# A change to a kernel

A Trainium2 kernel in raw Bass. Each change is traced through the code before it is run; then its result is given, and at the end why.

## The inputs

From the reference program:

~~~python
D_MODEL = 1024
BATCH = 1
SEQ = 512
DEPTH = 1
N_FOURIER_GROUPS = 4
FOURIER_GROUP_DIM = 128
FOURIER_WIDTH = N_FOURIER_GROUPS * FOURIER_GROUP_DIM
DIL_PATTERNS = ((128, 1), (512, 4), (2048, 16))
N_DIL_GROUPS = 3
HEADS_PER_DIL_GROUP = 4
DIL_HEAD_DIM = 64
DIL_HEADS = N_DIL_GROUPS * HEADS_PER_DIL_GROUP
DIL_WIDTH = DIL_HEADS * DIL_HEAD_DIM
DIL_OUT_WIDTH = HEADS_PER_DIL_GROUP * DIL_HEAD_DIM
MEM_LEN = 256
MEM_HEADS = 4
MEM_HEAD_DIM = 128
MEM_WIDTH = MEM_HEADS * MEM_HEAD_DIM
N_BRANCHES = 3
COL_A_END = FOURIER_WIDTH
COL_B_END = COL_A_END + 3 * DIL_WIDTH
COL_C_END = COL_B_END + MEM_WIDTH
COL_TOTAL = COL_C_END + N_BRANCHES * D_MODEL
REL_BUCKETS = 32
REL_MAX_DIST = 1024
PEER_HEADS = 8
PEER_KEYS = 128
PEER_EXPERTS = PEER_KEYS * PEER_KEYS
PEER_QUERY_DIM = 128
PEER_HALF = PEER_QUERY_DIM // 2
PEER_TOPK = 16
PEER_CHUNK = 128
ALPHA = (2.0 * DEPTH) ** 0.25
BETA = (8.0 * DEPTH) ** -0.25
LN_EPS = 1e-5
NEG_INF = -1e30
_drawn_inputs = setup_inputs
def setup_inputs(seed: int = 0) -> dict:
    key = jax.random.key(seed)
    ks = jax.random.split(key, 24)
    f32 = jnp.float32
    def nrm(k, shape, scale):
        return jax.random.normal(k, shape, f32) * scale
    return {
        "x": nrm(ks[0], (BATCH, SEQ, D_MODEL), 1.0),
        "mem": nrm(ks[1], (BATCH, MEM_LEN, D_MODEL), 1.0),
        "rel_bias": nrm(ks[2], (REL_BUCKETS, DIL_HEADS), 0.5),
        "ln0_g": 1.0 + nrm(ks[3], (D_MODEL,), 0.02),
        "ln0_b": nrm(ks[4], (D_MODEL,), 0.02),
        "w_in": nrm(ks[5], (DEPTH, D_MODEL, COL_TOTAL), D_MODEL ** -0.5),
        "b_in": nrm(ks[6], (DEPTH, COL_TOTAL), 0.02),
        "w_a": nrm(ks[7], (DEPTH, FOURIER_WIDTH, D_MODEL), FOURIER_WIDTH ** -0.5),
        "w_b": nrm(ks[8], (DEPTH, DIL_OUT_WIDTH, D_MODEL), DIL_OUT_WIDTH ** -0.5),
        "w_c": nrm(ks[9], (DEPTH, MEM_WIDTH, D_MODEL), MEM_WIDTH ** -0.5),
        "w_mem_kv": nrm(ks[10], (DEPTH, D_MODEL, 2 * MEM_WIDTH), D_MODEL ** -0.5),
        "w_o": nrm(ks[11], (DEPTH, D_MODEL, D_MODEL), BETA * D_MODEL ** -0.5),
        "ln1_g": 1.0 + nrm(ks[12], (DEPTH, D_MODEL), 0.02),
        "ln1_b": nrm(ks[13], (DEPTH, D_MODEL), 0.02),
        "w_pq": nrm(ks[14], (DEPTH, D_MODEL, PEER_HEADS * PEER_QUERY_DIM), D_MODEL ** -0.5),
        "sub_keys1": nrm(ks[15], (DEPTH, PEER_KEYS, PEER_HALF), PEER_HALF ** -0.5),
        "sub_keys2": nrm(ks[16], (DEPTH, PEER_KEYS, PEER_HALF), PEER_HALF ** -0.5),
        "u_tab": nrm(ks[17], (DEPTH, PEER_EXPERTS, D_MODEL), D_MODEL ** -0.5),
        "v_tab": nrm(ks[18], (DEPTH, PEER_EXPERTS, D_MODEL), BETA),
        "ln2_g": 1.0 + nrm(ks[19], (DEPTH, D_MODEL), 0.02),
        "ln2_b": nrm(ks[20], (DEPTH, D_MODEL), 0.02),
    }
def setup_inputs(seed=0):
    import zlib
    import numpy as np
    out = dict(_drawn_inputs(seed))
    spreads = {}
    factors = {'b_in': 3.191, 'ln2_g': 2.836, 'ln2_b': 2.949}
    for name, (base, spread) in spreads.items():
        noise = np.random.default_rng([zlib.crc32(name.encode()), seed]).standard_normal(out[name].shape)
        drawn = base * np.exp(spread * noise) if base else spread * noise
        out[name] = __import__('jax').numpy.asarray(drawn.astype(out[name].dtype))
    for name, factor in factors.items():
        out[name] = (out[name] * factor).astype(out[name].dtype)
    return out
~~~

## The kernel

This version passes the check below. Parts that the changes do not touch are left out, as marked.

~~~python
from contextlib import ExitStack
import math
import numpy as np
import concourse.bass as bass
from concourse import mybir
F32 = mybir.dt.float32
F32R = mybir.dt.float32r
BF16 = mybir.dt.bfloat16
U32 = mybir.dt.uint32
I32 = mybir.dt.int32
ALU = mybir.AluOpType
ACT = mybir.ActivationFunctionType
AX = mybir.AxisListType
P = 128
D = 1024
# ... lines 16 to 20 left out
DK = D // P
# ... lines 22 to 26 left out
BUCKETS = 32
# ... lines 28 to 31 left out
BETA_CUTS = [0, 512, 1024, 1536, 1792, 2048, 2304]
BETA_GROUP = [0, 0, 0, 0, 1, 2]
SCALE_B = HD ** -0.5
SCALE_C = 128 ** -0.5
ALPHA = 2.0 ** 0.25
EPS = 1e-5
RSQRT_GUESS = float(0x5F3759DF)
HEADS = 8
# ... lines 40 to 46 stand in the diff
DN = len(DENSE) * HEADS
GN = len(GATHER) * HEADS
STEPS = DN + GN
ROWS = 5
TAB_RING = 3
KEY_ROWS = KEYS
CHUNKS = 2
CW = KEYS // CHUNKS
BT = 8
BATCHES = GW // BT
# ... lines 57 to 69 stand in the diff
PAIRS = TILES * DIL_HEADS
BRANCH_ORDER = [(2 * jj + i, b) for jj in range(DK // 2) for b in range(3) for i in range(2)]
BRANCH_AT = {key: n for n, key in enumerate(BRANCH_ORDER)}
SIGS = 4
# ... lines 74 to 80 stand in the diff
    return chunk_pairs(c) + X_PAIRS[c] * b // BATCHES
def v_pairs(c, i):
    return x_pairs(c, BATCHES) + V_PAIRS[c] * i // CW
class Units:
    def __init__(self):
        self.index, self.bank, self.reader, self.ordinal, self.before = {}, {}, {}, {}, {}
# ... lines 87 to 89 left out
    def add(self, key, reader, bank=None, width=1):
        if bank is None:
            bank, self.turn = self.turn, (self.turn + 1) % BANKS
        self.before[key] = {self.owner[b] for b in range(bank, bank + width)} - {None}
# ... lines 94 to 98 left out
def gate_units(g):
    gates = []
    for n in range(0, len(BRANCH_ORDER), 2):
        two = BRANCH_ORDER[n:n + 2]
        gates += [(("G", g, j, b), "act") for j, b in two] + [(("Yo", g, j, b), "dve") for j, b in two]
# ... lines 104 to 124 stand in the diff
        out.append((("S", e), "act"))
        if e == CW - 4:
            out += [(("ET", r), "dve") for r in range(GT)]
    for c in range(CHUNKS):
        out += [(("X", c, b), "dve") for b in range(BATCHES)]
        for i in range(CW):
            out.append((("V", c * CW + i), None))
            if c + 1 < CHUNKS:
                out.append((("S", (c + 1) * CW + i), "act"))
# ... lines 134 to 180 left out
    for key, reader in tail[EARLY_GATES:]:
        u.add(key, reader)
    u.before["y"] = {u.owner[b] for b in range(2, 6)} - {None}
    for key, reader in dense_units():
# ... lines 185 to 213 left out
    for key, _ in tail_units():
# ... lines 215 to 219 left out
    for i, (key, last) in enumerate(c):
# ... lines 221 to 225 left out
def build(nc, x, mem, rel_bias, ln0_g, ln0_b, w_in, b_in, w_a, w_b, w_c, w_mem_kv, w_o,
# ... lines 227 to 236 left out
    with ctx:
# ... lines 238 to 246 left out
        hT_low = parts_at("hT_low", 90, 16, DK)
        w_high = [[parts_at(f"w_high{kb}", kb, 4, 4) for kb in halves]
                  for halves in ((66, 70), (130, 134), (84, 152), (60, 156))]
        w_low = [parts_at(f"w_low{slot}", kb, 8, DK) for slot, kb in enumerate((40, 48, 162, 170))]
        arena = sb("arena", [P, 186 * K])
        def at(kb, size):
            return arena[:, kb * K:(kb + size) * K]
        h = at(0, 16).rearrange("p (r d) -> p r d", r=TILES)
        hT = at(16, 16).rearrange("p (k s) -> p k s", k=DK)
        gains = at(32, 8).rearrange("p (a d) -> p a d", a=2)
        slot01 = at(40, 16).rearrange("p (s k n) -> p s k n", s=2, k=DK)
        o_0 = at(56, 5).rearrange("p (k s) -> p k s", k=10)
        merged = at(66, 12).rearrange("p (k s) -> p k s", k=DK)
        sig = at(78, 6).rearrange("p (b s) -> p b s", b=SIGS)
        part = at(84, 3).rearrange("p (b s) -> p b s", b=2)
        qT = at(61, 3).rearrange("p (b s) -> p b s", b=2)
        scores = [at(170, 16).rearrange("p (s k) -> p s k", s=GN), at(88, 16).rearrange("p (s k) -> p s k", s=DN)]
        u_ring = at(104, 4 * ROWS).rearrange("p (j d) -> p j d", j=ROWS)
        v_ring = at(124, 4 * ROWS).rearrange("p (j d) -> p j d", j=ROWS)
        ut_ring = at(144, 4 * TAB_RING).rearrange("p (j k e) -> p j k e", j=TAB_RING, k=DK)
        vt_ring = at(156, 4 * TAB_RING).rearrange("p (j d) -> p j d", j=TAB_RING)
        acts = at(40, 64).rearrange("p (e t) -> p e t", e=CW)
        y_acc = hT[:, :, 0:P]
        onehots = arena[:, 8 * K:16 * K].bitcast(BF16)
        hot2 = onehots[:, 0:2 * BT * KEYS].rearrange("p (b e t) -> p b e t", b=2, t=BT)
        hot1 = onehots[:, 2 * BT * KEYS:2 * BT * KEYS + BT * CW].rearrange("p (e t) -> p e t", t=BT)
        hot_at = 2 * BT * KEYS + BT * CW
        hotg_0 = onehots[:, hot_at:hot_at + 3 * BT * CW].rearrange("p (i e t) -> p i e t", i=3, t=BT)
        slot23 = at(162, 16).rearrange("p (s k n) -> p s k n", s=2, k=DK)
        o_1 = at(146, 15).rearrange("p (k s) -> p k s", k=10)
        zT = at(106, 32).rearrange("p (t s) -> p t s", t=16)
        kT = at(138, 4).rearrange("p (t s) -> p t s", t=4)
        vm = at(142, 4).rearrange("p (m n) -> p m n", m=2)
        v_sb = at(94, 12).rearrange("p (r n) -> p r n", r=TILES)
        B0 = DIL_HEADS * TABLES * P
        bias = arena[:, 66 * K:66 * K + B0].rearrange("p (h j m) -> p h j m", h=DIL_HEADS, j=TABLES)
        prob = at(84, 8).rearrange("p (b k) -> p b k", b=2)
        probT = at(178, 8).rearrange("p (b j q) -> p b j q", b=2, j=8)
        zaT = at(66, 8).rearrange("p (g s) -> p g s", g=4)
        pq = at(74, 16).rearrange("p (r g c) -> p r g c", r=TILES, g=4)
        cos_t = arena[:, 106 * K:106 * K + TILES * EVEN].rearrange("p (r n) -> p r n", r=TILES)
        sin_t = arena[:, 111 * K:111 * K + TILES * ODD].rearrange("p (r n) -> p r n", r=TILES)
        memT = zT[:, 8:12, :].rearrange("p a (b m) -> p (a b) m", m=MEM)
        mem_sb = zT[:, 12:16, :].rearrange("p (m a) b -> p m (a b)", m=2)
# ... lines 291 to 297 stand in the diff
        KK = sb("KK", [P, 2 * P])
        bT = sb("bT", [P, 50])
        early = sb("early", [P, 768 + 256 + 128 + 128 + 12])
        v_bias, chan = early[:, 0:768], early[:, 768:1024]
        keys, b_rows = early[:, 1024:1152], early[0:50, 1152:1280]
        relb = early[0:BUCKETS, 1280:1292]
# ... lines 304 to 308 left out
        s12b = early[:, 0:256]
        cand = early[:, 256:512].rearrange("p (a b) -> p a b", a=TOPK)
        candb = early[:, 512:768].rearrange("p (a b) -> p a b", a=TOPK)
        pick = early[:, 768:1280].rearrange("p (x k a) -> p x k a", x=2, k=TOPK)
        v12, i12 = sb("v12", [P, 2, TOPK]), sb("i12", [P, 2, TOPK], U32)
        best, pos = sb("best", [P, STEPS, TOPK]), sb("pos", [P, TOPK], U32)
        ab = sb("ab", [P, 2, TOPK], U32)
        iota_f, iota_u = sb("iota_f", [P, TOPK]), sb("iota_u", [P, TOPK], U32)
        iota_x = sb("iota_x", [P, KEYS, BT], BF16)
        e12 = sb("e12", [P, 2, TOPK])
        keys_of = sb("keys_of", [P, 2, DN, TOPK])
        experts = sb("experts", [P, GN, TOPK], U32)
        neg_max = sb("neg_max", [P, STEPS])
        gate, gate_sum = sb("gate", [P, STEPS, TOPK]), sb("gate_sum", [P, STEPS])
        gate_inv = sb("gate_inv", [P, STEPS])
        dots, act, coef = sb("dots", [P, 2, TOPK]), sb("act", [P, 2, TOPK]), sb("coef", [P, 2, TOPK])
        keyT = sb("keyT", [P, 2, GW], BF16)
        gateT = at(168, 2).bitcast(BF16)[:, 0:3 * GW].rearrange("p (i t) -> p i t", i=3)
        rest = early[:, 256:512].rearrange("p (i t) -> p i t", i=2)
        hotg_1 = sb("hotg_1", [P, 3, CW, BT], BF16)
# ... lines 329 to 340 left out
        h0_ready, h1_ready = sem("h0_ready"), sem("h1_ready")
# ... lines 342 to 355 left out
        def bank(key, lo=0, hi=512):
            return ps[:, units.bank[key], lo:hi]
        def two_banks(key, lo, hi):
            b = units.bank[key]
            return ps[:, b:b + 2, :].rearrange("p a b -> p (a b)")[:, lo:hi]
        def wait_full(eng, key):
            eng.wait_ge(full, units.index[key] + 1)
        def wait_done(eng, key):
# ... lines 364 to 371 stand in the diff
            g, i = divmod(s, DN)
            return scores[g][:, i, :]
        def landed_at(n):
            return 16 * (n // ROWS + 1)
# ... lines 376 to 384 left out
        def _(sp):
            row = lambda a: a.rearrange("(a n) -> a n", a=1).broadcast_to([P, D])
            sp.dma_start(mem_sb, mem[0].rearrange("(m p) d -> p m d", p=P)).then_inc(mem_in, 16)
            def load(i):
                key, _, slot, before, _ = chunks[i]
                what, n = key[0:2]
                if before is not None:
                    wait_full(sp, before)
                dst = slot01[:, slot] if slot < 2 else slot23[:, slot - 2]
                cols = slice(n * CHUNK, (n + 1) * CHUNK)
                w = {"kv": w_mem_kv, "in": w_in, "a": w_a, "b": w_b, "c": w_c, "o": w_o, "pq": w_pq}[what][0]
                sp.dma_start(dst[:, 0:w.shape[0] // P, :], w.rearrange("(k p) n -> p k n", p=P)[:, :, cols]
                             ).then_inc(ring_in[slot], 16)
            load(0)
            for r in range(TILES):
                sp.dma_start(h[:, r, :], x_rows[r]).then_inc(x_in, 16)
            for i in range(1, 5):
                load(i)
            wait_full(sp, ("beta", 5))
            sp.dma_start(cos_t, c_cos.rearrange("(r p) s -> p r s", p=P)).then_inc(fourier_in, 16)
            sp.dma_start(sin_t, c_sin.rearrange("(r p) s -> p r s", p=P)).then_inc(fourier_in, 16)
            for i in range(5, 8):
                load(i)
            sp.wait_ge(beta_out, 16)
            sp.dma_start(beta_copies, beta_dram.unsqueeze(1).broadcast_to([DIL_HEADS * TABLES, P, DELTAS])
# ... lines 410 to 412 left out
            wait_full(sp, ("z", 2 * QK[-1] + 1))
            sp.wait_ge(beta_copied, 16)
            sp.dma_start(bias.rearrange("p h j m -> p (h j) m"),
                         bass.AP(tensor=beta_copies.tensor, offset=P - 1,
                                 ap=[[DELTAS - 1, P], [P * DELTAS, DIL_HEADS * TABLES], [1, P]])
# ... lines 418 to 424 stand in the diff
                sp.dma_start(ut_ring[:, e % TAB_RING], u_cols[e]).then_inc(ut_landed[e % TAB_RING], 16)
            def v_table(e):
                if e >= TAB_RING:
                    sp.wait_ge(vt_used, e - TAB_RING + 1)
                sp.dma_start(vt_ring[:, e % TAB_RING, :], v_tab[0, e * KEYS:(e + 1) * KEYS, :]
                             ).then_inc(vt_landed[e % TAB_RING], 16)
            for e in range(TAB_RING):
                u_table(e)
            sp.wait_ge(h1_ready, TILES)
# ... lines 434 to 440 stand in the diff
                u_table(e)
            for e in range(TAB_RING, KEYS):
                v_table(e)
                if CW + e < KEYS:
                    u_table(CW + e)
            sp.wait_ge(u_used, GN * TOPK)
            sp.wait_ge(h_out, 16)
            sp.dma_start(h_back, h_kept.rearrange("p (r d) -> p r d", r=GT)).then_inc(h_in, 16)
            for n, t in enumerate(GATHER):
                sp.wait_ge(out_ready, n + 1)
                sp.dma_start(out_rows[t], h[:, t, :]).then_inc(out_stored, 16)
            for n, t in enumerate(DENSE):
                sp.wait_ge(out_ready, GT + n + 1)
                sp.dma_start(out_rows[t], h_back[:, n, :]).then_inc(out_stored, 16)
            sp.wait_ge(out_stored, 16 * TILES)
        @block.gpsimd
        def _(pool):
# ... lines 458 to 460 left out
            nc.gpsimd.iota(iota_w, [[1, KEYS], [0, BT]], base=0, channel_multiplier=0).then_inc(consts, 1)
# ... lines 462 to 507 left out
        def _(pe):
# ... lines 509 to 515 left out
            def mm(dst, lhsT, rhs, start, stop):
                return nc.tensor.matmul(dst, lhsT, rhs, start=start, stop=stop, skip_group_check=True)
            def product(key, dst, pairs):
                begin(key)
                for n, (lhsT, rhs) in enumerate(pairs):
                    last = mm(dst, lhsT, rhs, n == 0, n == len(pairs) - 1)
                last.then_inc(full, 1)
            def transposes(key, srcs):
                begin(key)
                for n, src in enumerate(srcs):
                    last = nc.tensor.transpose(bank(key, n * P, (n + 1) * P), src, ident[:])
                last.then_inc(full, 1)
# ... lines 528 to 549 left out
            for b in range(6):
                lo, hi, g = BETA_CUTS[b], BETA_CUTS[b + 1], BETA_GROUP[b]
# ... lines 552 to 566 left out
            for r in range(TILES):
                for gg in range(2):
                    key = ("PQ", r, gg)
                    begin(key)
                    for g in range(2):
                        last = mm(bank(key, g * 256, (g + 1) * 256), zaT[:, 2 * gg + g, r * P:(r + 1) * P], chan,
                                  True, True)
                    last.then_inc(full, 1)
            wait_done(pe, ("PQ", TILES - 1, 1))
            pe.wait_ge(fourier_in, 32)
            for g in range(4):
                key = ("Y", g)
                begin(key)
                for lo, table, part_of in ((0, cos_t, pq[:, :, g, 0:P]), (EVEN, sin_t, pq[:, :, g, P:2 * P])):
                    for r in range(TILES):
                        last = mm(bank(key, lo, lo + table.shape[2]), part_of[:, r, :], table[:, r, :],
                                  r == 0, r == TILES - 1)
                last.then_inc(full, 1)
# ... lines 585 to 596 left out
            def raw_scores(i):
# ... lines 598 to 600 left out
                rows = slice(HD * (hd % 2), HD * (hd % 2) + HD)
                toks = slice(r * P, (r + 1) * P)
                mm(two_banks(key, 768, 1024), zT[:, 12 + hd, toks], kT[:, hd, :], True, True)
                mm(two_banks(key, 0, 512), zT[rows, hd // 2, toks], zT[rows, 6 + hd // 2, :], True, True)
                for g in (1, 2):
                    last = mm(two_banks(key, 384 + 128 * g, 512 + 128 * g), zT[rows, 2 * g + hd // 2, toks],
                              zT[rows, 6 + 2 * g + hd // 2, toks], True, True)
                last.then_inc(full, 1)
            def attended(i):
# ... lines 610 to 614 left out
                for j in range(6):
                    tile, g = (j, 0) if j < 4 else (r, j - 3)
                    col = g * 256 + (hd // 2) * P
                    mm(bank(key, 0, P), v_sb[:, tile, col:col + P], probT[:, i % 2, j, :], j == 0, j == 5)
                for m in range(2):
                    last = mm(bank(key, P, 2 * P), vm[:, m, hd * P:(hd + 1) * P], probT[:, i % 2, 6 + m, :],
                              m == 0, m == 1)
                last.then_inc(full, 1)
            def tail_unit(key):
                what, g = key[0:2]
                if what == "G":
                    j, b = key[2:]
                    w = chunk(chunk_of(key))
                    product(key, bank(key, 0, WIDTHS[g]), [(w[:, k, (j % 2) * P:(j % 2 + 1) * P], hT[:, k, tokens(g)])
                                                           for k in range(DK)])
                elif what == "Yo":
# ... lines 631 to 635 left out
                elif what == "WO":
                    c, r = key[2:]
                    w = chunk(chunk_of(key))
                    if (c, r) == (0, 0):
                        wait_done(pe, ("Yo", g, DK - 1, 2))
                    product(key, bank(key, 0, CHUNK), [(merged[:, k, r * P:(r + 1) * P], w[:, k, :])
# ... lines 642 to 648 stand in the diff
                    w = chunk(chunk_of(key))
                    if n == 0:
                        wait_done(pe, ("h1T", GROUPS[g][-1], 1))
# ... lines 652 to 663 stand in the diff
                    r = key[1]
                    pe.wait_ge(shares_ready, 1)
                    steps = slice(r * HEADS, (r + 1) * HEADS)
                    shares_of = slice(GN + r * HEADS, GN + (r + 1) * HEADS)
# ... lines 668 to 670 left out
            for c in range(3):
                w = chunk(("in", VV[0] + c))
                for r in range(TILES):
                    product(("v", c, r), bank(("v", c, r), 0, CHUNK),
                            [(hT[:, k, r * P:(r + 1) * P], w[:, k, :]) for k in range(DK)])
            wait_done(pe, ("v", 2, TILES - 1))
            tail = tail_units()
            for i in range(PAIRS + 1):
                if i + 1 < PAIRS:
                    raw_scores(i + 1)
                if i == PAIRS:
                    for key, _ in tail[:EARLY_GATES]:
                        tail_unit(key)
# ... lines 684 to 690 left out
            for key, _ in tail[EARLY_GATES:]:
                tail_unit(key)
            def table_dots(e):
                key = ("S", e)
                pe.wait_ge(ut_landed[e % TAB_RING], 16 * (e // TAB_RING + 1))
                product(key, bank(key, 0, GW), [(ut_ring[:, e % TAB_RING, k, :], hT[:, k, GW:2 * GW]) for k in range(DK)])
            def scatter(c, b):
# ... lines 698 to 701 left out
                for t in range(BT):
                    for i in range(3):
                        last = mm(bank(key)[:, t:BT * CW:BT], hot2[:, n % 2, :, t], hotg[n % 2][:, i, :, t],
                                  i == 0, i == 2)
                last.then_inc(full, 1)
            def table_sums(e):
                if e % CW == 0:
                    wait_done(pe, ("X", e // CW, BATCHES - 1))
                pe.wait_ge(vt_landed[e % TAB_RING], 16 * (e // TAB_RING + 1))
                for r in range(GT):
                    for half in range(2):
                        last = mm(y_ps[:, r, half * 512:(half + 1) * 512],
                                  acts[:, e % CW, r * P:(r + 1) * P],
                                  vt_ring[:, e % TAB_RING, half * 512:(half + 1) * 512], e == 0, e == KEYS - 1)
                last.then_inc(vt_used, 1)
# ... lines 717 to 732 left out
        def _(sca):
            done = emptied["act"]
            def take(key, dst, src, func=ACT.Copy, **kw):
                wait_full(sca, key)
                nc.scalar.activation(dst, src, func, **kw).then_inc(done, 1)
            for m in range(2):
                for q in range(2):
                    take(("memT", m, q), memT[:, 4 * q:4 * q + 4, m * P:(m + 1) * P], quads(bank(("memT", m, q))))
            for n in range(4):
                take(("kT", n), kT[:, n, :], bank(("kT", n), 0, MEM))
            for c in range(2):
                for m in range(2):
                    take(("vm", c, m), vm[:, m, c * CHUNK:(c + 1) * CHUNK], bank(("vm", c, m), 0, CHUNK))
            take(("bT",), bT[:], bank(("bT",), 0, 50))
            wait_done(sca, ("bT",))
            wait_done(sca, ("beta", 5))
            for r in range(TILES):
                for q in range(2):
                    take(("h0T", r, q), hT[:, 4 * q:4 * q + 4, r * P:(r + 1) * P], quads(bank(("h0T", r, q))))
            for n in range(4):
                take(("z", n), zaT[:, n, :], bank(("z", n)), ACT.Identity, bias=bT[:, n:n + 1])
            for n in list(range(4, 16)) + list(range(22, 26)):
                place = n - 4 if n < 16 else n - 10
                take(("z", n), zT[:, place, :], bank(("z", n)), ACT.Identity, bias=bT[:, n:n + 1])
            def exps(i):
                sca.wait_ge(nm_ready, i + 1)
                if i >= 2:
                    wait_full(sca, ("T1", i - 2))
# ... lines 761 to 766 left out
            for i in range(PAIRS):
                if i + 1 < PAIRS:
                    exps(i + 1)
                if i >= 2:
                    wait_full(sca, ("O", i - 2))
                take(("T0", i), probT[:, i % 2, 0:4, :], quads(bank(("T0", i))))
            def tail_unit(key):
                what, g = key[0:2]
                if what == "G":
                    j, b = key[2:]
                    at_n = BRANCH_AT[j, b]
                    if at_n >= SIGS or g >= 1:
                        wait_done(sca, ("Yo", g - (at_n < SIGS)) + BRANCH_ORDER[at_n - SIGS])
                    n = 2 * GA[0] + 8 * b + j
                    take(key, sig[:, at_n % SIGS, 0:WIDTHS[g]], bank(key, 0, WIDTHS[g]), ACT.Sigmoid, bias=bT[:, n:n + 1])
                elif what == "h1T":
                    tile, q = key[1:]
                    take(key, hT[:, 4 * q:4 * q + 4, tile * P:(tile + 1) * P], quads(bank(key)))
# ... lines 785 to 801 stand in the diff
                                     accum_out=gate_sum[:, s:s + 1]).then_inc(gate_ready, 1)
            def activate(s):
                sca.wait_ge(u_used, (s + 1) * TOPK)
                nc.scalar.activation(act[:, s % 2, :], dots[:, s % 2, :], ACT.Gelu).then_inc(act_ready, 1)
            def after_pairs(lo, hi):
                for p in range(lo, hi):
                    s, k = divmod(p, TOPK)
                    if k == TOPK - 1 and s < GN:
                        activate(s)
                    if k == TOP_AT and s + 2 < GN:
                        gates_of(s + 2)
            def table_acts(e):
                if e >= CW:
                    sca.wait_ge(vt_used, e - CW + 1)
                take(("S", e), acts[:, e % CW, :], bank(("S", e), 0, GW), ACT.Gelu)
            tail, n = tail_units(), 0
# ... lines 818 to 839 stand in the diff
                for i in range(CW):
                    if c + 1 < CHUNKS:
                        table_acts((c + 1) * CW + i)
                    after_pairs(v_pairs(c, i), v_pairs(c, i + 1))
        @block.vector
        def _(dve):
# ... lines 846 to 861 left out
            def layer_norm(x, tiles, c, landed, value, ready):
                n = len(tiles)
                at_n = slice(tiles[0], tiles[0] + n)
                for m in range(0, n, GT):
                    for i, r in enumerate(tiles[m:m + GT]):
# ... lines 867 to 869 left out
                    c.link(*[nc.vector.bn_aggr(moments[:, r, :], stats[:, i, :, :].rearrange("p a b -> p (a b)"))
                             for i, r in enumerate(tiles[m:m + GT])])
# ... lines 872 to 897 left out
            for b in range(6):
                key = ("beta", b)
                wait_full(dve, key)
                lo, hi = BETA_CUTS[b], BETA_CUTS[b + 1]
# ... lines 902 to 926 left out
            half = P // 2
            for g in range(4):
# ... lines 929 to 938 left out
                nc.vector.tensor_copy(tile_of(0)[:, 0:P:half], bank(key, ODD, EVEN)).then_inc(done, 1)
# ... lines 940 to 999 left out
            def tail_unit(key):
                what, g = key[0:2]
                wait_full(dve, key)
                if what == "Yo":
                    j, b = key[2:]
                    wait_done(dve, ("G", g, j, b))
                    n, m = BRANCH_AT[j, b], WIDTHS[g]
                    into, gated = merged[:, j, 0:m], part[:, n % 2, 0:m]
                    if b == 0:
                        nc.vector.tensor_tensor(into, sig[:, n % SIGS, 0:m], bank(key, 0, m), ALU.mult
                                                ).then_inc(done, 1)
                    else:
                        c.link(nc.vector.tensor_tensor(gated, sig[:, n % SIGS, 0:m], bank(key, 0, m), ALU.mult))
                        wait_done(dve, ("Yo", g, j, b - 1))
                        nc.vector.tensor_tensor(into, into, gated, ALU.add).then_inc(done, 1)
                elif what == "WO":
                    n, r = key[2:]
                    tile = GROUPS[g][r]
                    cols = slice(n * CHUNK, (n + 1) * CHUNK)
                    nc.vector.scalar_tensor_tensor(out=h[:, tile, cols], in0=h[:, tile, cols], scalar=ALPHA,
                                                   in1=bank(key, 0, CHUNK), op0=ALU.mult, op1=ALU.add
                                                   ).then_inc(done, 1)
                elif what == "ET":
                    r = key[1]
                    cols = slice(r * P, (r + 1) * P)
                    for x in range(2):
                        nc.vector.tensor_copy(keyT[:, x, cols], bank(key, x * P, (x + 1) * P))
                    whole = bank(key, 2 * P, 3 * P)
                    c.link(nc.vector.tensor_copy(gateT[:, 0, cols], whole))
                    c.link(nc.vector.tensor_tensor(rest[:, 0, :], whole, gateT[:, 0, cols], ALU.subtract))
                    c.link(nc.vector.tensor_copy(gateT[:, 1, cols], rest[:, 0, :]))
                    c.link(nc.vector.tensor_tensor(rest[:, 1, :], rest[:, 0, :], gateT[:, 1, cols], ALU.subtract))
                    nc.vector.tensor_copy(gateT[:, 2, cols], rest[:, 1, :]).then_inc(done, 1)
            def first_norm(g):
# ... lines 1034 to 1043 stand in the diff
                    src = score_of(s) if r == 0 else s12b
                    c.link(*[nc.vector.max(v12[:, x, lo:hi], half(src, x)) for x in range(2)])
                    c.add(*[nc.vector.max_index(i12[:, x, lo:hi], v12[:, x, lo:hi], half(src, x)) for x in range(2)])
                    if r == 0:
                        c.add(*[nc.vector.match_replace(half(s12b, x), v12[:, x, lo:hi], half(src, x), LOWEST)
                                for x in range(2)])
                    c.wait()
            def top_pairs(s):
                c.link(nc.vector.tensor_tensor(cand, v12[:, 0, :].unsqueeze(2).broadcast_to([P, TOPK, TOPK]),
                                               v12[:, 1, :].unsqueeze(1).broadcast_to([P, TOPK, TOPK]), ALU.add))
                flat = lambda t: t.rearrange("p a b -> p (a b)")
                for r in range(2):
                    lo, hi = 8 * r, 8 * r + 8
                    src = flat(cand if r == 0 else candb)
                    c.link(nc.vector.max(best[:, s, lo:hi], src))
                    c.add(nc.vector.max_index(pos[:, lo:hi], best[:, s, lo:hi], src))
                    if r == 0:
                        c.add(nc.vector.match_replace(flat(candb), best[:, s, lo:hi], src, LOWEST))
                    c.wait()
                if s < GN:
                    nc.vector.tensor_scalar(neg_max[:, s:s + 1], best[:, s, 0:1], -1.0, None, ALU.mult
                                            ).then_inc(best_ready, 1)
                c.link(nc.vector.tensor_scalar(ab[:, 0, :], pos[:], 4, None, ALU.logical_shift_right),
                       nc.vector.tensor_scalar(ab[:, 1, :], pos[:], TOPK - 1, None, ALU.bitwise_and))
                c.link(nc.vector.tensor_tensor(
                    pick.rearrange("p x k a -> p (x k) a"),
                    ab[:].rearrange("p x k -> p (x k)").unsqueeze(2).broadcast_to([P, 2 * TOPK, TOPK]),
                    iota_f[:].unsqueeze(1).broadcast_to([P, 2 * TOPK, TOPK]), ALU.is_equal))
                c.link(nc.vector.tensor_tensor(
                    pick, pick, i12[:].unsqueeze(2).broadcast_to([P, 2, TOPK, TOPK]), ALU.mult))
                if s >= GN:
                    c.add(nc.vector.tensor_reduce(keys_of[:, :, s - GN, :], pick, AX.X, ALU.add))
                else:
                    c.link(nc.vector.tensor_reduce(e12[:], pick, AX.X, ALU.add))
# ... lines 1078 to 1089 stand in the diff
                nc.vector.tensor_tensor(gate[:, mine, :], gate[:, mine, :],
                                        gate_inv[:, mine].unsqueeze(2).broadcast_to([P, DN, TOPK]), ALU.mult
                                        ).then_inc(shares_ready, 1)
            def one_hots(k, b):
# ... lines 1094 to 1096 left out
                elif n == 0:
# ... lines 1098 to 1101 left out
                toks = slice(b * BT, (b + 1) * BT)
                rows = slice(k * CW, (k + 1) * CW)
                wide = lambda t, m: t[:, toks].unsqueeze(1).broadcast_to([P, m, BT])
                c.link(nc.vector.tensor_tensor(hot1, iota_x[:, rows, :], wide(keyT[:, 0, :], CW), ALU.is_equal))
                nc.vector.tensor_tensor(hot2[:, n % 2], iota_x[:], wide(keyT[:, 1, :], KEYS), ALU.is_equal)
                nc.vector.tensor_tensor(
                    hotg[n % 2], hot1.unsqueeze(1).broadcast_to([P, 3, CW, BT]),
                    gateT[:, :, toks].unsqueeze(2).broadcast_to([P, 3, CW, BT]), ALU.mult).then_inc(hot_ready, 1)
            def dot(s, k):
# ... lines 1111 to 1115 left out
                nc.vector.tensor_tensor_reduce(row, row, h[:, GATHER[s // HEADS], :], 1.0, 0.0, ALU.mult, ALU.add,
# ... lines 1117 to 1124 left out
            def weigh(s, k):
                n = s * TOPK + k
                dve.wait_ge(v_landed[n % ROWS], landed_at(n))
                row = v_ring[:, n % ROWS, :].rearrange("p (a b) -> p a b", a=DK)
                by = coef[:, s % 2, k:k + 1]
                if n % (HEADS * TOPK) == 0:
# ... lines 1131 to 1135 left out
            def gathered_norm(i):
                t = GATHER[i]
                dve.wait_ge(v_used, (i + 1) * HEADS * TOPK)
                parts_of = h[:, t, :].rearrange("p (a b) -> p a b", a=DK)
# ... lines 1140 to 1142 left out
            def pairs(lo, hi):
                for p in range(lo, hi):
                    s, k = divmod(p, TOPK)
                    if s < GN:
# ... lines 1147 to 1153 stand in the diff
                        weigh(*divmod(n, TOPK))
                    if s + 2 < GN:
                        if k == TOP_AT:
                            top_halves(s + 2)
                            top_pairs(s + 2)
                    if n + 1 == HEADS * TOPK:
                        gathered_norm(0)
            def take_spread(k, b):
                key = ("X", k, b)
                wait_full(dve, key)
                if b == 0:
                    wait_done(dve, ("S", k * CW + CW - 1))
                mine = acts[:, :, b * BT:(b + 1) * BT]
                nc.vector.tensor_tensor(mine, bank(key).rearrange("p (e t) -> p e t", t=BT), mine, ALU.mult
                                        ).then_inc(done, 1)
            dve_tail = [key for key, reader in tail_units() if reader == "dve"]
            for key in [key for key in dve_tail if key[1] == 0]:
                tail_unit(key)
            first_norm(0)
            for n, key in enumerate([key for key in dve_tail if key[1] == 1]):
                tail_unit(key)
                if FIRST_TOPS - 4 < n <= FIRST_TOPS:
# ... lines 1176 to 1191 stand in the diff
                    if b + 1 < BATCHES:
                        one_hots(k, b + 1)
                    take_spread(k, b)
                    pairs(x_pairs(k, b), x_pairs(k, b + 1))
                pairs(v_pairs(k, 0), v_pairs(k, CW))
            gathered_norm(1)
            dve.wait_ge(vt_used, KEYS)
# ... lines 1199 to 1202 left out
            layer_norm(lambda r: h_back[:, r - GT, :], list(DENSE), c, ln2_in, 32, out_ready)
def t5_bucket(rel):
    half, exact = BUCKETS // 2, BUCKETS // 4
    n = np.abs(rel)
    nf = np.maximum(n, 1).astype(np.float32)
    large = exact + (np.log(nf / exact) / np.float32(math.log(1024 / exact)) * (half - exact)).astype(np.int32)
    return np.where(rel > 0, half, 0) + np.where(n < exact, n, np.minimum(large, half - 1))
def shape_constants():
# ... lines 1211 to 1213 left out
    for j in range(TABLES):
# ... lines 1215 to 1218 left out
        elif j == TABLES - 2:
# ... lines 1220 to 1256 left out
~~~

## The check

Each version is built for the chip and then run in the instruction-level simulator with its race detector on. The run must end, and the outputs must be finite and agree with the reference within bounds. A version can fail by a data race, a semaphore race, a deadlock, NaN or inf, wrong values, a read of memory that it has not written, or a refusal by the build. The simulator fills memory that was never written with NaN and refuses most reads of bytes that still belong to an earlier tile.

## Change 1, to the kernel above

~~~diff
--- before.py
+++ after.py
@@ -40,7 +40,8 @@
 TOPK = 16
 KEYS = 128
 LOWEST = -3.0e38
-GROUPS = ((0,), (1, 2, 3))
+GROUPS = ((0,), (2, 3), (1,))
+NORM_AT = {tile: n + 1 for n, tile in enumerate(tile for g in GROUPS for tile in g)}
 WIDTHS = tuple(len(tiles) * P for tiles in GROUPS)
 GATHER = (0, 1)
 DENSE = (2, 3)
@@ -57,13 +58,15 @@
 LAG = TOPK + 5
 PAIRS_IN = GN * TOPK + LAG
 TOP_AT = 6
-TAIL_PAIRS = 56
-TOP_PAIRS = 8
-REST_PAIRS = 26
+TAIL_PAIRS = 30
+TOP_PAIRS = 20
+REST_PAIRS = 32
 X_PAIRS = (4, 4)
-V_PAIRS = (118, PAIRS_IN - TAIL_PAIRS - TOP_PAIRS - REST_PAIRS - sum(X_PAIRS) - 118)
+V_PAIRS = (115, PAIRS_IN - TAIL_PAIRS - TOP_PAIRS - REST_PAIRS - sum(X_PAIRS) - 115)
 FIRST_TOPS = 6
-TAIL_UNITS = 36
+TAIL_UNITS = 32
+LAST_UNITS = 28
+TOPS_LATE = 8
 HELD = 48
 ZA, QK, VV, QC, GA = range(0, 2), range(2, 8), range(8, 11), range(11, 13), range(13, 25)
 SPLIT = list(QK) + list(QC)
@@ -74,7 +77,9 @@
 EARLY_GATES = 2
 EARLY_NEXT = 8
 def tail_pairs(n):
-    return max(0, TAIL_PAIRS * (n - FIRST_TOPS) // (TAIL_UNITS - 1 - FIRST_TOPS))
+    if n < TAIL_UNITS:
+        return max(0, TAIL_PAIRS * (n - FIRST_TOPS) // (TAIL_UNITS - 1 - FIRST_TOPS))
+    return TAIL_PAIRS + (TOP_PAIRS - TOPS_LATE) * (n + 1 - TAIL_UNITS) // LAST_UNITS
 def chunk_pairs(c):
     return TAIL_PAIRS + TOP_PAIRS + REST_PAIRS + (X_PAIRS[0] + V_PAIRS[0] if c else 0)
 def x_pairs(c, b):
@@ -104,21 +109,19 @@
     return gates
 def out_units(g):
     return [(("WO", g, c, r), "dve") for c in range(4) for r in range(len(GROUPS[g]))]
-def score_units(g, n):
-    return [(("SC", g, n, part), "act") for part in range(len(score_tiles(g)))]
-def score_tiles(g):
-    return (DENSE, GROUPS[1][0:1]) if g else (GROUPS[0],)
 def query_units(g):
     out = [(("h1T", tile, q), "act") for tile in GROUPS[g] for q in range(2)]
     for n in range(HEADS):
         out.append((("Q", g, n), "act"))
         if n >= 1:
-            out += score_units(g, n - 1)
-    return out + score_units(g, HEADS - 1)
+            out.append((("SC", g, n - 1), "act"))
+    return out + [(("SC", g, HEADS - 1), "act")]
 def tail_units():
-    first, second = gate_units(0), gate_units(1)
-    return (first + out_units(0) + second[:EARLY_NEXT] + query_units(0) + second[EARLY_NEXT:] + out_units(1)
-            + query_units(1))
+    out = gate_units(0) + out_units(0)
+    for g in range(1, len(GROUPS)):
+        later = gate_units(g)
+        out += later[:EARLY_NEXT] + query_units(g - 1) + later[EARLY_NEXT:] + out_units(g)
+    return out + query_units(len(GROUPS) - 1)
 def dense_units():
     out = []
     for e in range(CW):
@@ -291,7 +294,7 @@
         onehot = zT[0:BUCKETS, 0:5, :].rearrange("p a b -> p (a b)")[:, 0:TABLES * DELTAS]
         mask = hT[0:DIL_HEADS, 0:5, :].rearrange("p a b -> p (a b)")[:, 0:TABLES * DELTAS]
         beta = at(56, 10)[0:DIL_HEADS, 0:TABLES * DELTAS]
-        o = [o_0, o_1]
+        o = [o_0, o_1[:, :, P:3 * P], o_1[:, :, 0:P]]
         h_back = u_ring[:, 0:GT, :]
         iota_w = at(182, 4).bitcast(U32).rearrange("p (e t) -> p e t", t=BT)
         ident = sb("ident", [P, P])
@@ -364,8 +367,10 @@
             eng.wait_ge(emptied[units.reader[key]], units.ordinal[key])
         def tokens(g):
             return slice(GROUPS[g][0] * P, GROUPS[g][0] * P + WIDTHS[g])
+        def scores_done(s):
+            return ("SC", 2 * (s // HEADS) if s < GN else 1, s % HEADS)
         def attended_of(r):
-            return o[0] if r == 0 else o[1][:, :, (r - 1) * P:r * P]
+            return o_0 if r == 0 else o_1[:, :, (r - 1) * P:r * P]
         def query(g, n):
             return qT[:, (g * HEADS + n) % 2, 0:WIDTHS[g]]
         def score_of(s):
@@ -418,7 +423,7 @@
                          ).then_inc(bias_in, 16)
             for i in range(15, len(chunks)):
                 load(i)
-            wait_full(sp, ("Yo", 1, DK - 1, 2))
+            wait_full(sp, ("Yo", 2, DK - 1, 2))
             def u_table(e):
                 if e >= TAB_RING:
                     wait_full(sp, ("S", e - TAB_RING))
@@ -434,7 +439,7 @@
             sp.dma_start(h_kept.rearrange("p (r d) -> p r d", r=GT), h[:, GT:TILES, :]).then_inc(h_out, 16)
             sp.dma_start(gains[:, 0, :], row(ln2_g[0])).then_inc(ln2_in, 16)
             sp.dma_start(gains[:, 1, :], row(ln2_b[0])).then_inc(ln2_in, 16)
-            wait_full(sp, ("Q", 1, HEADS - 1))
+            wait_full(sp, ("Q", 2, HEADS - 1))
             for e in range(TAB_RING):
                 v_table(e)
             for e in range(TAB_RING, CW + TAB_RING):
@@ -642,7 +647,7 @@
                                                        for k in range(DK)])
                 elif what == "h1T":
                     tile, q = key[1:]
-                    pe.wait_ge(h1_ready, tile + 1)
+                    pe.wait_ge(h1_ready, NORM_AT[tile])
                     transposes(key, [h[:, tile, d * P:(d + 1) * P] for d in range(4 * q, 4 * q + 4)])
                 elif what == "Q":
                     n = key[2]
@@ -652,12 +657,11 @@
                     product(key, bank(key, 0, WIDTHS[g]), [(w[:, k, (n % 2) * P:(n % 2 + 1) * P], hT[:, k, tokens(g)])
                                                            for k in range(DK)])
                 elif what == "SC":
-                    n, half = key[2:]
+                    n = key[2]
                     wait_done(pe, ("Q", g, n))
                     begin(key)
-                    for i, tile in enumerate(score_tiles(g)[half]):
-                        r = tile - GROUPS[g][0]
-                        last = mm(bank(key, i * 2 * KEYS, (i + 1) * 2 * KEYS), query(g, n)[:, r * P:(r + 1) * P],
+                    for r in range(len(GROUPS[g])):
+                        last = mm(bank(key, r * 2 * KEYS, (r + 1) * 2 * KEYS), query(g, n)[:, r * P:(r + 1) * P],
                                   KK[:], True, True)
                     last.then_inc(full, 1)
                 elif what == "ET":
@@ -785,17 +789,17 @@
                 elif what == "Q":
                     n = key[2]
                     if n >= 2:
-                        wait_full(sca, score_units(g, n - 2)[-1][0])
+                        wait_full(sca, ("SC", g, n - 2))
                     elif g >= 1:
-                        wait_full(sca, score_units(g - 1, HEADS - 2 + n)[-1][0])
+                        wait_full(sca, ("SC", g - 1, HEADS - 2 + n))
                     take(key, query(g, n), bank(key, 0, WIDTHS[g]))
                 elif what == "SC":
-                    n, half = key[2:]
-                    if g == 1 and half == 0:
+                    n = key[2]
+                    if g == 1:
                         take(key, scores[1].rearrange("p (r n) k -> p r n k", r=GT)[:, :, n, :],
                              bank(key).rearrange("p (r k) -> p r k", r=GT))
                     else:
-                        take(key, scores[0][:, g * HEADS + n, :], bank(key, 0, 2 * KEYS))
+                        take(key, scores[0][:, g // 2 * HEADS + n, :], bank(key, 0, 2 * KEYS))
             def gates_of(s):
                 sca.wait_ge(best_ready, s + 1)
                 nc.scalar.activation(gate[:, s, :], best[:, s, :], ACT.Exp, bias=neg_max[:, s:s + 1],
@@ -818,22 +822,23 @@
             for key, reader in tail:
                 if reader == "act":
                     tail_unit(key)
-                elif key[1] == 1:
+                elif key[1] >= 1:
                     if n == FIRST_TOPS:
                         for s in range(2):
                             gates_of(s)
                     if n >= FIRST_TOPS + 2:
                         after_pairs(tail_pairs(n - 3), tail_pairs(n - 2))
                     n += 1
-            after_pairs(tail_pairs(n - 3), TAIL_PAIRS)
-            top_pairs = lambda e: TAIL_PAIRS + min(TOP_PAIRS, e * TOP_PAIRS // HELD)
+            after_pairs(tail_pairs(n - 3), tail_pairs(n - 1))
+            top_pairs = lambda e: tail_pairs(TAIL_UNITS + LAST_UNITS - 1) + min(TOPS_LATE, e * TOPS_LATE // 24)
+            rest_pairs = lambda e: top_pairs(CW) + REST_PAIRS * max(0, e - 28) // (CW - 28)
             for e in range(CW):
                 if e == HELD:
                     sca.wait_ge(logits_ready, 1)
                     nc.scalar.activation(gate[:, GN:STEPS, :], gate[:, GN:STEPS, :], ACT.Exp).then_inc(exps_ready, 1)
                 table_acts(e)
                 after_pairs(top_pairs(e), top_pairs(e + 1))
-            after_pairs(top_pairs(CW), chunk_pairs(0))
+                after_pairs(rest_pairs(e), rest_pairs(e + 1))
             for c in range(CHUNKS):
                 for b in range(BATCHES):
                     after_pairs(x_pairs(c, b), x_pairs(c, b + 1))
@@ -1034,10 +1039,7 @@
                 wait_done(dve, ("WO", g, 3, len(GROUPS[g]) - 1))
                 layer_norm(h_tile, list(GROUPS[g]), c, gain_in, 64, h1_ready)
             def top_halves(s):
-                if s < GN:
-                    wait_done(dve, ("SC", s // HEADS, s % HEADS, s // HEADS))
-                else:
-                    wait_done(dve, ("SC", 1, s % HEADS, 0))
+                wait_done(dve, scores_done(s))
                 half = lambda t, x: t[:, x * KEYS:(x + 1) * KEYS]
                 for r in range(2):
                     lo, hi = 8 * r, 8 * r + 8
@@ -1078,12 +1080,14 @@
                     nc.vector.scalar_tensor_tensor(out=experts[:, s, :], in0=e12[:, 0, :], scalar=float(KEYS),
                                                    in1=e12[:, 1, :], op0=ALU.mult, op1=ALU.add
                                                    ).then_inc(expert_ready, 1)
-            def shares():
+            def logits():
                 mine = slice(GN, STEPS)
                 c.wait()
                 nc.vector.tensor_tensor(gate[:, mine, :], best[:, mine, :],
                                         best[:, mine, 0:1].broadcast_to([P, DN, TOPK]), ALU.subtract
                                         ).then_inc(logits_ready, 1)
+            def shares():
+                mine = slice(GN, STEPS)
                 dve.wait_ge(exps_ready, 1)
                 c.link(nc.vector.tensor_reduce(gate_sum[:, mine], gate[:, mine, :], AX.X, ALU.add))
                 c.link(nc.vector.reciprocal(gate_inv[:, mine], gate_sum[:, mine]))
@@ -1147,7 +1151,7 @@
                         dot(s, k)
                     n = p - LAG
                     if n == 0:
-                        wait_full(dve, ("SC", 0, HEADS - 1, 0))
+                        wait_full(dve, ("SC", 0, HEADS - 1))
                     if n >= 0:
                         if n % TOPK == 0:
                             coefficient(n // TOPK)
@@ -1176,16 +1180,31 @@
                     half = n - (FIRST_TOPS - 3)
                     (top_pairs if half % 2 else top_halves)(half // 2)
                 pairs(tail_pairs(n - 1) if n else 0, tail_pairs(n))
-            first_norm(1)
-            for i in range(DN):
+                if key == ("WO", 1, 3, len(GROUPS[1]) - 1):
+                    first_norm(1)
+            soon = DN - TOPS_LATE
+            for m, key in enumerate([key for key in dve_tail if key[1] == 2]):
+                tail_unit(key)
+                if key[0] == "Yo":
+                    lo, hi = (soon * max(0, m + i - 3) // (LAST_UNITS - 8) for i in range(2))
+                    for i in range(min(lo, soon), min(hi, soon)):
+                        top_halves(GN + i)
+                        top_pairs(GN + i)
+                n = TAIL_UNITS + m
+                pairs(tail_pairs(n - 1), tail_pairs(n))
+            first_norm(2)
+            for i in range(soon, DN):
                 top_halves(GN + i)
                 top_pairs(GN + i)
-                pairs(TAIL_PAIRS + TOP_PAIRS * i // DN, TAIL_PAIRS + TOP_PAIRS * (i + 1) // DN)
+                at = TAIL_PAIRS + TOP_PAIRS - DN + i
+                pairs(at, at + 1)
+            logits()
+            at = TAIL_PAIRS + TOP_PAIRS
+            pairs(at, at + REST_PAIRS * 3 // 4)
             shares()
-            pairs(TAIL_PAIRS + TOP_PAIRS, TAIL_PAIRS + TOP_PAIRS + REST_PAIRS // 2)
             for r in range(GT):
                 tail_unit(("ET", r))
-            pairs(TAIL_PAIRS + TOP_PAIRS + REST_PAIRS // 2, chunk_pairs(0))
+            pairs(at + REST_PAIRS * 3 // 4, chunk_pairs(0))
             for k in range(CHUNKS):
                 one_hots(k, 0)
                 for b in range(BATCHES):
~~~

### Trace

1. The hunks, in order.
- GROUPS becomes ((0,), (2,3), (1,)). NORM_AT gives a tile's place in the norm order, and WIDTHS becomes 128, 256, 128.
- Pair pacing changes: TAIL_PAIRS 30, TOP_PAIRS 20, REST_PAIRS 32, V_PAIRS 115 and a remainder, TAIL_UNITS 32, LAST_UNITS 28, TOPS_LATE 8.
- `tail_pairs` gains a second slope. SC becomes one unit per head, and `tail_units` loops over three groups.
- `o` holds three views of o_0 and o_1. `scores_done` and `attended_of` follow, and the SP waits name group 2.
- PE: the h1T wait and the SC loop. ScalarE: Q waits, SC destinations and pair pacing.
- VectorE: `first_norm(1)` moves up, a group 2 loop appears, and `shares` splits into `logits` and `shares`.

2. Views. o_1 is 15 KiB, or 3840 floats, divided by 10: 384 columns, for tiles 1, 2 and 3. Group 1 takes `o_1[:, :, P:3 * P]` (tiles 2, 3) and group 2 takes `o_1[:, :, 0:P]` (tile 1). `attended_of(r)` writes `(r - 1) * P`, so r=2 lands at column 128 and r=1 at 0. `tokens(1)` is 256:512 and `tokens(2)` is 128:256. The views match the tokens.

3. Norm order. NORM_AT is {0:1, 2:2, 3:3, 1:4}. VectorE runs `first_norm(0)`, then `first_norm(1)` after ("WO",1,3,1), then `first_norm(2)`. With one increment per tile (the increment line is left out, though SP's `h1_ready, TILES` wants four), tile 3 waits for 3 and tile 1 for 4. SP's store of h tiles 2 and 3 waits for all four.

4. Does an early h1T overwrite hT columns still needed? Tiles 2 and 3 are transposed after all group 1 gates on PE, and `take` waits for the full count, so those gate matmuls have completed. Group 2 gates read only columns 128:256. y_acc lies on columns 0:128, and its first write still follows `wait_full(dve, ("SC", 0, HEADS - 1))`, after the last Q of tile 0. No later unit reads columns 0:128. Closed.

5. Score addresses. Group 0 writes scores[0] slots 0..7, and group 2 writes `g // 2 * HEADS + n`, slots 8..15 (178..186 KiB). Group 1 fills scores[1] through "p (r n) k": slot r*8+n, which VectorE reads as s-GN. One SC of group 1 is 2*256 = 512 fp32, exactly one 2 KiB bank, the Trainium skill's limit for a matmul output. `scores_done` gives SC 0 for s<8, SC 2 for 8..15 and SC 1 for 16..31; each is the unit that writes them.

6. Is scores[1], 88..104 KiB, free when written earlier? Group 2 gates then run, using sig 78..84, part 84..87 and merged 66..78, all at or below 87. u_ring starts at 104. v_sb, prob and pq belong to attention and Fourier, before the tail. Slot 3 (170..178) overlaps the group 0 scores; which chunk takes which slot stands in left-out lines, and the prefix of the unit order up to the group 0 queries is unchanged.

7. Reuse of 88..104 by acts: e=48 writes at 88 KiB, and ScalarE waits for `logits_ready` at HELD=48. `logits()` follows all sixteen dense top searches and a `c.wait()`. Closed.

8. SP. u_table writes 144..156 over o_1, and its wait is now ("Yo",2,7,2), the last reader of o_1 in PE order. v_table writes 156..168 over slot 2 after ("Q",2,7), the last weight use.

9. Pair counts. PAIRS_IN is 16*16+21 = 277. V_PAIRS[1] = 277-30-20-32-8-115 = 72. `chunk_pairs(0)` is 82, `chunk_pairs(1)` is 201, and 201+4+72 = 277. tail_pairs: n=6 gives 0, n=31 gives 30, n=32 gives 30, n=59 gives 42. Group 1 has 24+8 = 32 VectorE units and group 2 has 24+4 = 28, so both constants agree.
VectorE after the tail: at = 30+20-16+i, from i=8 at 42 to i=15 ending at 50; then 50..74, shares, ET, 74..82.
ScalarE after the loop has n=60: 57's value to 59's value, 42. `top_pairs` climbs 42 to 50 by e=24, and `rest_pairs` 50 to 82 from e=28 to 64. No pair is skipped or repeated.

10. Dense searches in the group 2 loop: soon=8, lo and hi step as 8*(m-3)//20 and 8*(m-2)//20. First trip m=0 is 0,0; m=5 gives 0,1; m=22 ends at 8; m=23 is empty. Could m=5 wait for a score too late? Query units of group 1 follow the first eight group 2 units, Yo m=0..3. Their norm precedes m=0 on VectorE, and ScalarE takes every SC 1 before the G units of Yo m=4. No cycle.

11. ScalarE against VectorE in the tail. At unit n ScalarE needs pairs up to tail_pairs(n-2), done by VectorE at unit n-2, which needs only earlier G units. In return `coefficient(s)` at pair 16s+21 needs `activate(s)` at pair 16s+15. For s=0 ScalarE reaches pair 15 at n=22 while VectorE meets pair 21 at unit 25. For s=1 pair 31 is at n=38 and pair 37 at unit 50. Both close in order.

12. The dense loop. Pair 53 wants activate(2) at pair 47: ScalarE e=17. Pair 69 wants pair 63: rest_pairs(44) = 50+32*16//36 = 64, so e=43, before HELD. At e=48 ScalarE waits for logits, already placed before pair 50. So `shares` after pair 73 gets `exps_ready`.
Pair 79 on ScalarE: rest_pairs(62) = 80, so e=61. It needs VectorE pair 79, which follows ET. PE issues ET after S 60, needing shares and at most banks emptied by ScalarE up to e=60; that step reaches only rest_pairs(61) = 79, pair 78. Then `take` of S 61 precedes the wait. No cycle.
Pair 85 needs activate(4), done at e=61.

13. Splitting shares: between the halves VectorE runs pairs with `top_halves(5)` at pair 54 and `top_halves(6)` at 70. These write best and keys scratch for s<16, and `coefficient` reads gate rows s<16. ScalarE's in-place Exp covers gate rows 16..31. `gates_of` writes rows below 16. Disjoint. `rest` shares bytes with cand; the last search before ET, at pair 70, ended its reads with `c.wait()`, and the next is at pair 86.

14. Scratch shared by interleaved searches: each `top_halves` ends with `c.wait()`, and `top_pairs` links its chain, so pending `c.add` of keys_of is waited on by the next link. ScalarE `Q` guards qT with SC(g, n-2) or SC(g-1, 6+n), the same parity slot. sig for group 2's first four gates waits on Yo of group 1's last four.

15. Chunk slots, the body of `begin` and the bank assignment for the dense units are left out. They appear to follow `tail_units()` and the keys, but nothing printed proves or breaks them.

16. Every printed order closes. The riskiest new access is the early scores[1] write and its later overwrite by acts, closed by `sca.wait_ge(logits_ready, 1)`; the riskiest wait is pair 79 around ET, closed by the order in step 12. The remaining risk is in left-out chunk and bank lines. The forecast is a pass.

Verdict before the run: it passes the check (chance of passing: 82 in 100).

### Result

The version passed the check.

## Why change 1 passed

A near version deadlocked:

~~~text
DeadlockException: Deadlock detected!
simulate(): machine quiescent with 54 timeline(s) still parked — deadlock:
  core 0 I-1190: parked on SemWait { wait: SyncWait { sync_type: semaphore, id: 137, ant_name: Some("u_used"), wait_mode: sem_ge_imm, wait_value: Some(51), wait_reg: None }, receive_overhead_ns: 8 }
  core 0 I-12297: parked on SemWait { wait: SyncWait { sync_type: semaphore, id: 150, ant_name: Some("exps_ready"), wait_mode: sem_ge_imm, wait_value: Some(1), wait_reg: None }, receive_overhead_ns: 7 }
[cut]
~~~

From that version to this one:

~~~diff
--- before.py
+++ after.py
@@ -1081,5 +1081,5 @@
                                                    in1=e12[:, 1, :], op0=ALU.mult, op1=ALU.add
                                                    ).then_inc(expert_ready, 1)
-            def shares():
+            def logits():
                 mine = slice(GN, STEPS)
                 c.wait()
@@ -1087,4 +1087,6 @@
                                         best[:, mine, 0:1].broadcast_to([P, DN, TOPK]), ALU.subtract
                                         ).then_inc(logits_ready, 1)
+            def shares():
+                mine = slice(GN, STEPS)
                 dve.wait_ge(exps_ready, 1)
                 c.link(nc.vector.tensor_reduce(gate_sum[:, mine], gate[:, mine, :], AX.X, ALU.add))
@@ -1181,10 +1183,10 @@
                 if key == ("WO", 1, 3, len(GROUPS[1]) - 1):
                     first_norm(1)
-            early = DN - TOPS_LATE
+            soon = DN - TOPS_LATE
             for m, key in enumerate([key for key in dve_tail if key[1] == 2]):
                 tail_unit(key)
                 if key[0] == "Yo":
-                    lo, hi = (early * max(0, m + i - 3) // (LAST_UNITS - 8) for i in range(2))
-                    for i in range(min(lo, early), min(hi, early)):
+                    lo, hi = (soon * max(0, m + i - 3) // (LAST_UNITS - 8) for i in range(2))
+                    for i in range(min(lo, soon), min(hi, soon)):
                         top_halves(GN + i)
                         top_pairs(GN + i)
@@ -1192,14 +1194,16 @@
                 pairs(tail_pairs(n - 1), tail_pairs(n))
             first_norm(2)
-            for i in range(early, DN):
+            for i in range(soon, DN):
                 top_halves(GN + i)
                 top_pairs(GN + i)
                 at = TAIL_PAIRS + TOP_PAIRS - DN + i
                 pairs(at, at + 1)
+            logits()
+            at = TAIL_PAIRS + TOP_PAIRS
+            pairs(at, at + REST_PAIRS * 3 // 4)
             shares()
-            pairs(TAIL_PAIRS + TOP_PAIRS, TAIL_PAIRS + TOP_PAIRS + REST_PAIRS // 2)
             for r in range(GT):
                 tail_unit(("ET", r))
-            pairs(TAIL_PAIRS + TOP_PAIRS + REST_PAIRS // 2, chunk_pairs(0))
+            pairs(at + REST_PAIRS * 3 // 4, chunk_pairs(0))
             for k in range(CHUNKS):
                 one_hots(k, 0)
~~~

It could most easily break between ScalarE and VectorE around `exps_ready`. ScalarE now runs `rest_pairs` inside the dense loop. Since `rest_pairs(48)` = 50+32*20//36 = 67, it covers pairs up to 66 before the HELD step that issues the dense Exp. Among these are pair 54, where `gates_of(5)` (e=33) needs `best_ready` 6, and pair 63, where `activate(3)` (e=43) needs `u_used` 64. VectorE supplies both only by running pairs 54 and 63.

The passing code calls `logits()`, then `pairs(at, at + REST_PAIRS * 3 // 4)` (50 to 73), and only then `shares()`, which waits for `exps_ready`.

The near version put that wait straight after the subtraction, with VectorE at 50 pairs. Its message fits: one instruction is parked on `exps_ready` 1, and another on `u_used` 51, one beyond the 50 dots done. The second is likely a Pool gather; ScalarE's own wait, likely `best_ready` 6, is in the cut part.

In the original kernel ScalarE ran the rest pairs after the loop, and VectorE had all pairs below 64 done before `shares`.

The rule, that a wait must not precede work its producer needs first, follows from the code's order; the message confirms the deadlock.

On a chip. No chip run of this version is shown, and a pass in the simulator leaves that open.

The trace in hindsight. Step 12 decided it: activate(3) at e=43 falls before HELD, and `shares` comes after pair 73. It left out `gates_of(5)` at pair 54 (e=33), which VectorE's pairs 50 to 73 also cover.

Step 11 is false in "needs only earlier G units": at VectorE unit 37 (m=5), `top_halves(GN + i)` also waits for ("SC", 1, 0). Step 10 has that wait in order, so the conclusion stands.

The result settles, for the simulated run, the doubts of steps 6 and 15 on chunk slots and banks, and step 3's increment. Those steps rested on left-out lines, as did step 14's account of `c.add` and `c.link`, whose code is not printed.

To carry over. When one engine's paced work is moved ahead of a step that signals another engine, list every wait that work now meets before the signal, and check that the other engine produces each of them before it waits for that signal.
